# A change to a kernel

A Trainium2 kernel in Tile. Each change is traced through the code before it is run; then its result is given, and at the end why.

## The inputs

From the reference program:

~~~python
D_MODEL = 1024
BATCH = 1
SEQ = 256
DEPTH = 4
CTX_LEN = 256
GRID_W = 64
N_MIXERS = 3
N_DA = (DEPTH + 2) // 3
N_SW = (DEPTH + 1) // 3
N_SSD = DEPTH // 3
N_MOD = 6
NORM_EPS = 1e-6
ROPE_THETA = 10000.0
NEG_INF = -1e30
DA_HEADS = 8
DA_HEAD_DIM = 64
DA_WIDTH = 2 * DA_HEADS * DA_HEAD_DIM
DA_SCALE = DA_HEAD_DIM ** -0.5
DA_Q_BLOCK = 128
SW_HEADS = 16
SW_KV_HEADS = 4
SW_GROUP = SW_HEADS // SW_KV_HEADS
SW_HEAD_DIM = 64
SW_Q_WIDTH = SW_HEADS * SW_HEAD_DIM
SW_KV_WIDTH = SW_KV_HEADS * SW_HEAD_DIM
SW_WINDOW = 128
SW_BLOCK = 128
SW_SCALE = SW_HEAD_DIM ** -0.5
SSD_INNER = 2 * D_MODEL
SSD_HEAD_DIM = 64
SSD_HEADS = SSD_INNER // SSD_HEAD_DIM
SSD_GROUPS = 4
SSD_HPG = SSD_HEADS // SSD_GROUPS
SSD_STATE = 128
SSD_CONV = 5
SSD_CHUNK = 128
SSD_BC = SSD_GROUPS * SSD_STATE
SSD_CONV_CH = SSD_INNER + 2 * SSD_BC
SSD_IN = SSD_INNER + SSD_CONV_CH + 2 * SSD_HEADS
FFN_HIDDEN = -(-8 * D_MODEL // (3 * 256)) * 256
kernel_name = 'hybrid_interleaved_diffusion_trunk'
def setup_inputs(seed: int = 0) -> dict:
    key = jax.random.key(seed)
    ks = jax.random.split(key, 24)
    def nrm(k, shape, scale):
        return jax.random.normal(k, shape, jnp.float32) * scale
    D = D_MODEL
    dt0 = jnp.exp(jax.random.uniform(ks[20], (N_SSD, 2, SSD_HEADS), jnp.float32,
                                     minval=math.log(1e-3), maxval=math.log(1e-1)))
    return {
        'x': nrm(ks[0], (BATCH, SEQ, D), 1.0),
        'c': nrm(ks[1], (BATCH, D), 1.0),
        'ctx': nrm(ks[2], (BATCH, CTX_LEN, D), 1.0),
        'c_ctx': nrm(ks[3], (D,), 1.0),
        'ada_w': nrm(ks[4], (DEPTH, D, N_MOD * D), 0.5 * D ** -0.5),
        'ada_b': nrm(ks[5], (DEPTH, N_MOD * D), 0.02),
        'norm_g': 1.0 + nrm(ks[6], (DEPTH, 4, D), 0.05),
        'ffn_w_in': nrm(ks[7], (DEPTH, D, 2 * FFN_HIDDEN), D ** -0.5),
        'ffn_w_out': nrm(ks[8], (DEPTH, FFN_HIDDEN, D), FFN_HIDDEN ** -0.5),
        'da_w_qkv': nrm(ks[9], (N_DA, D, 3 * DA_WIDTH), D ** -0.5),
        'da_w_o': nrm(ks[10], (N_DA, DA_WIDTH, D), DA_WIDTH ** -0.5),
        'da_lambda': nrm(ks[11], (N_DA, 4, DA_HEAD_DIM), 0.1),
        'da_subln': 1.0 + nrm(ks[12], (N_DA, 2 * DA_HEAD_DIM), 0.05),
        'sw_w_qkv': nrm(ks[13], (N_SW, D, SW_Q_WIDTH + 2 * SW_KV_WIDTH), D ** -0.5),
        'sw_w_o': nrm(ks[14], (N_SW, SW_Q_WIDTH, D), SW_Q_WIDTH ** -0.5),
        'sw_sink': nrm(ks[15], (N_SW, SW_HEADS), 0.5),
        'ssd_w_in': nrm(ks[16], (N_SSD, D, SSD_IN), D ** -0.5),
        'ssd_conv_w': nrm(ks[17], (N_SSD, SSD_CONV, SSD_CONV_CH), SSD_CONV ** -0.5),
        'ssd_conv_b': nrm(ks[18], (N_SSD, SSD_CONV_CH), 0.02),
        'ssd_a_log': jnp.log(jax.random.uniform(ks[19], (N_SSD, 2, SSD_HEADS), jnp.float32, minval=1.0, maxval=16.0)),
        'ssd_dt_bias': dt0 + jnp.log(-jnp.expm1(-dt0)),
        'ssd_d_skip': 1.0 + nrm(ks[21], (N_SSD, SSD_HEADS), 0.1),
        'ssd_norm': 1.0 + nrm(ks[22], (N_SSD, SSD_INNER), 0.05),
        'ssd_w_out': nrm(ks[23], (N_SSD, SSD_INNER, D), SSD_INNER ** -0.5),
    }
def setup_inputs(seed=0):
    import zlib
    import numpy as np
    out = dict(_drawn_inputs(seed))
    spreads = {}
    factors = {'sw_sink': 8.0, 'ssd_conv_b': 7.923, 'ssd_d_skip': 8.0, 'ssd_norm': 4.151}
    for name, (base, spread) in spreads.items():
        noise = np.random.default_rng([zlib.crc32(name.encode()), seed]).standard_normal(out[name].shape)
        drawn = base * np.exp(spread * noise) if base else spread * noise
        out[name] = __import__('jax').numpy.asarray(drawn.astype(out[name].dtype))
    for name, factor in factors.items():
        out[name] = (out[name] * factor).astype(out[name].dtype)
    return out
~~~

## The kernel

This version passes the check below. Parts that the changes do not touch are left out, as marked.

~~~python
import itertools
import math
from contextlib import ExitStack, nullcontext
import numpy as np
import concourse.bass as bass
import concourse.tile as tile
from concourse import mybir
F32 = mybir.dt.float32
F32R = mybir.dt.float32r
I32 = mybir.dt.int32
AF = mybir.ActivationFunctionType
AL = mybir.AluOpType
AX = mybir.AxisListType
P = 128
D = 1024
KD = D // P
NT = 512
HALF = 256
# ... lines 19 to 24 left out
def f32(ap):
    return ap.bitcast(F32)
# ... lines 27 to 79 left out
def host_inputs(x, c, ctx, c_ctx, ada_w, ada_b, norm_g, ffn_w_in, ffn_w_out, da_w_qkv, da_w_o, da_lambda, da_subln, sw_w_qkv, sw_w_o, sw_sink,
# ... lines 81 to 98 left out
    a["fout0"] = np.stack([block_rows(ffn_w_out[i][: 2 * P], 2, 512)[0] for i in range(DEPTH)])
    a["fout1"] = np.stack([block_rows(ffn_w_out[i][2 * P :], 4, 256) for i in range(DEPTH)])
    for k, v in CONST_ARR.items():
        a["cst_" + k] = v
    nd = da_w_qkv.shape[0]
    a["daqk"] = np.stack(
# ... lines 105 to 109 left out
    a["dav"] = np.stack([pack_cols(da_w_qkv[j][:, 2 * D :], 256) for j in range(nd)])
    a["dao"] = np.stack([pack_cols(da_w_o[j], P) for j in range(nd)])
# ... lines 112 to 114 left out
    a["swqk"] = pack_cols(np.concatenate([sw[:, D : D + 256], q], axis=1), P)
    a["swv"] = pack_cols(sw[:, D + 256 :], 256)
    a["swo"] = pack_cols(so.reshape(4, 4, 64, D).transpose(1, 0, 2, 3).reshape(D, D), P)
    a["sink"] = np.ascontiguousarray(np.broadcast_to(sw_sink[0].reshape(1, 16), (P, 16)))
    w = ssd_w_in[0]
    z, xs, bm, cm, dt = np.split(w, [2 * D, 4 * D, 4 * D + 512, 4 * D + 1024], axis=1)
    cols = []
    for g in range(4):
        r, n = slice(512 * g, 512 * (g + 1)), slice(P * g, P * (g + 1))
        cols += [bm[:, n], cm[:, n], xs[:, r], z[:, r]]
    a["ssi"] = pack_cols(np.concatenate(cols, axis=1), P)
# ... lines 126 to 129 left out
    a["ssdtp"] = np.ascontiguousarray(np.stack([ssd_dt_bias[0].reshape(64), ssd_a_log[0].reshape(64)], axis=1))
    a["ssng"] = np.ascontiguousarray(
        np.stack([fm(ssd_norm[0]), fm(np.repeat(ssd_d_skip[0], 64))], axis=1)
# ... lines 133 to 138 left out
class Trunk:
# ... lines 140 to 148 left out
    ENG_GATE = ENG_SSQ = ENG_YO = 'vector'
    ENG_CD = 'gpsimd'
    ENG_MADD = 'vector'
    ACTTAP = 0
    SUMO = 7
    SUMH = (4, 2, 1)
    SUMOX = 6
    SUMHX = (4, 2)
# ... lines 157 to 171 stand in the diff
        self.tc, self.nc, self.ins, self.outs = tc, tc.nc, ins, outs
        self.layers = layers
        self.ctx = ctx
        pool = lambda n, **k: ctx.enter_context(tc.tile_pool(name=n, bufs=1, **k))
        self.main = pool("main")
        self.ps = pool("ps", space=bass.MemoryType.PSUM)
        self.dram = pool("dram", space=bass.MemoryType.DRAM)
        self.hs = None
        self.uid = 0
        self.poolw = set()
        self.wq, self.wloaded, self.wpos = [], {}, 0
        self.adaq = []
        self.adapend = []
    def t(self, shape, tag, bufs=1, dt=F32, pool=None):
        self.uid += 1
        return (pool or self.main).tile(list(shape), dt, tag=tag, name=f"{tag}_{self.uid}", bufs=bufs)
    def early(self):
        return self.tc.high_priority(self.EVP) if self.EVP else nullcontext()
    def psum(self, tag, w=512):
        self.uid += 1
        bufs = self.PSB[tag]
        return self.ps.tile([P, w], F32, tag=tag, name=f"{tag}_{self.uid}", bufs=bufs)
    def spec(self, key, ap, kc, w):
        if key[0] == "fin" and key[2] < self.POOLN or key[0] in ("daqk", "swqk") and len(self.wq) - self.mix0 < self.POOLM:
            self.poolw.add(len(self.wq))
        if key[0] == "ssi" and (len(self.wq) - self.mix0) % 10 in self.POOLS:
            self.poolw.add(len(self.wq))
        self.wq.append((key, ap, kc, w))
    def load_w(self, n):
        key, ap, kc, w = self.wq[n]
        nc = self.nc
        raw = self.t([P, kc, w], "wr", self.WR)
        h = self.t([P, kc, w], "wh", self.WB, F32R)
        l = self.t([P, kc, w], "wl", self.WB, F32R)
        nc.sync.dma_start(out=raw, in_=ap.rearrange("p (k n) -> p k n", k=kc))
        nc.scalar.activation(h, raw, AF.Copy)
        eng = nc.gpsimd if n in self.poolw or self.POOLCONV and n % self.POOLCONV == 0 else nc.vector
        eng.tensor_tensor(out=l, in0=raw, in1=f32(h), op=AL.subtract)
        self.wloaded[n] = W(h, l, kc, w)
    def next_w(self, key):
        n = self.wpos
        self.wpos += 1
        assert self.wq[n][0] == key, (self.wq[n][0], key)
        for m in range(n, min(len(self.wq), n + 1 + self.LOOK)):
            if m not in self.wloaded:
                self.load_w(m)
        if n % self.ADA_EVERY == 0:
            self.ada_step()
        return self.wloaded.pop(n) if m != n else self.wloaded[n]
    def lin(self, out, parts, c, ah, al, s):
        mm = self.nc.tensor.matmul
        a, b = s
        todo = [(wt, kw, ka) for wt, ks in parts for kw, ka in enumerate(ks)]
        for j, (wt, kw, ka) in enumerate(todo):
            wh = wt.h[:, kw, c * P : (c + 1) * P]
            wl = wt.l[:, kw, c * P : (c + 1) * P]
            mm(out, wh, ah[ka][:, a:b], start=j == 0, stop=False)
            mm(out, wh, al[ka][:, a:b], start=False, stop=False)
            mm(out, wl, ah[ka][:, a:b], start=False, stop=j == len(todo) - 1)
# ... lines 231 to 233 left out
    def ada_part(self, i, s, q):
        nc = self.nc
        if q == 0:
            self.adaps = self.psum("ad")
        for t in range(4 * q, 4 * q + 4):
            raw = self.t([P, 2, 512], "wr", self.WR)
            nc.sync.dma_start(out=raw, in_=self.ins["adaw"][i, s, t].rearrange("p (b n) -> p b n", b=2))
            k = t // 2
            for b in range(2):
                g = 64 * (t % 2) + 32 * b
                nc.tensor.matmul(
                    self.adaps[g : g + 32, :], self.act[:, k, :], raw[:, b, :], start=k == 0, stop=k == KD - 1,
                    skip_group_check=True, tile_position=(0, g),
                )
        if q == 3:
            ev = self.t([P, 512], "adaev", 1)
            nc.scalar.activation(ev, self.adaps, AF.Copy)
            self.adapend.append((i, s, ev))
    def ada_finish(self):
        nc = self.nc
        tt = nc.vector.tensor_tensor
# ... lines 255 to 259 left out
        for j in (2 * s, 2 * s + 1):
            m = self.m[i][j]
            bias = self.adab[:, i, 8 * j : 8 * j + 8].rearrange("p (q f) -> p q f", q=2)
# ... lines 263 to 267 left out
            if n is not None:
                if j in (1, 4):
                    nc.vector.tensor_scalar(out=m, in0=m, scalar1=1.0, scalar2=None, op0=AL.add)
                tt(out=m, in0=m, in1=self.ng[:, i, n, :].unsqueeze(2).to_broadcast([P, KD, 2]), op=AL.mult)
    def ada_step(self):
        if self.adapend:
            self.ada_finish()
        if self.adaq:
            self.ada_part(*self.adaq.pop(0))
    def ada_flush(self, i, j):
        upto = (i, j // 2)
        while self.adaq and self.adaq[0][:2] <= upto:
            self.ada_part(*self.adaq.pop(0))
        while self.adapend and self.adapend[0][:2] <= upto:
            self.ada_finish()
    def rsqrt(self, y, x, n):
        nc = self.nc
        tt, ts = nc.vector.tensor_tensor, nc.vector.tensor_scalar
        xh = self.t([P, n], f"rs_xh{n}", 2)
        a = self.t([P, n], f"rs_a{n}", 2)
        ts(out=y.bitcast(I32), in0=x.bitcast(I32), scalar1=-0.5, scalar2=1597463007.0, op0=AL.mult, op1=AL.add)
        ts(out=xh, in0=x, scalar1=-0.5, scalar2=None, op0=AL.mult)
        for _ in range(3):
            tt(out=a, in0=y, in1=y, op=AL.mult)
            tt(out=a, in0=a, in1=xh, op=AL.mult)
            nc.vector.scalar_tensor_tensor(out=y, in0=a, scalar=1.5, in1=y, op0=AL.add, op1=AL.mult)
    def stat(self, groups, div=D):
        nc = self.nc
        n = len(groups)
        ps = self.psum("sm")
        for j, chunks in enumerate(groups):
            for t in range(2):
                c = 2 * j + t
                for k, q in enumerate(chunks):
# ... lines 302 to 307 left out
        nc.vector.tensor_scalar(out=x, in0=ps[:, : 2 * n], scalar1=1.0 / div, scalar2=EPS, op0=AL.mult, op1=AL.add)
        self.rsqrt(y, x, 2 * n)
        r = self.psum("sm")
# ... lines 311 to 313 left out
    def gated(self, f, src, gate, s):
        nc = self.nc
        a, b = STREAMS[s]
        si = 0 if s == "c" else 1
        if f % 4 == 0:
            self.sq = self.t([P, 4, HALF], "sq", 2)
            self.sqs = [] if f == 0 else self.sqs
        q = self.sq[:, f % 4, :]
        nc.scalar.activation(q, src, AF.Square)
        nc.scalar.activation(self.o[f][:, a:b], src, AF.Identity, scale=gate[:, f, si : si + 1])
        if 0 < f <= (self.SUMO if self.hidden else self.SUMOX):
            getattr(nc, self.ENG_OACC).tensor_tensor(out=self.sqs[0], in0=self.sqs[0], in1=q, op=AL.add)
        else:
            self.sqs.append(q)
    def wide(self, t, k0, n, s):
        a, b = STREAMS[s]
        return t[:, k0 : k0 + n, a:b]
# ... lines 331 to 373 stand in the diff
        self.oall = self.t([P, KD, NT], "o")
        cut = lambda t: [t[:, k, :] for k in range(KD)]
        self.u = cut(self.uhall), cut(self.ulall)
        self.o = cut(self.oall)
    def ffn_specs(self, i):
        def fin(p):
            for j in range(sum(IN_PARTS[:p]), sum(IN_PARTS[: p + 1])):
                for x in range(2):
                    self.spec(("fin", i, j, x), self.ins["fin"][i, j, x], KD, P)
        def fout(p):
            for t in range(2 if p == 0 else 4):
                if p == 0:
                    self.spec(("fout", i, p, t), self.ins["fout0"][i, t], 2, 512)
                else:
                    self.spec(("fout", i, p, t), self.ins["fout1"][i, p - 1, t], 4, 256)
# ... lines 389 to 396 left out
    def ffn(self, i, u, streams, pool, gate, after):
# ... lines 398 to 401 left out
        def unit(j, wg, wu, s):
            a, b = s
            w = b - a
            pg, pu = self.psum("mm"), self.psum("sc")
            self.lin(pg[:, :w], [(wg, range(KD))], 0, u[0], u[1], s)
            self.lin(pu[:, :w], [(wu, range(KD))], 0, u[0], u[1], s)
            sg = self.t([P, NT], "sg", 2, pool=pool)
            hd = self.t([P, NT], "hd", 2, pool=pool)
            with self.early():
                nc.scalar.activation(sg[:, :w], pg[:, :w], AF.Silu)
                nc.vector.tensor_tensor(out=hd[:, :w], in0=pu[:, :w], in1=sg[:, :w], op=AL.mult)
            hh, hl = hid[j]
            nc.scalar.activation(hh[:, a:b], hd[:, :w], AF.Copy)
            nc.vector.tensor_tensor(out=hl[:, a:b], in0=hd[:, :w], in1=f32(hh[:, a:b]), op=AL.subtract)
        def fin(js, order):
            ws = []
            for j in js:
                hid[j] = tuple(self.t([P, NT], "hid", HID_TILES, F32R, pool=pool) for _ in range(2))
                ws.append((j, self.next_w(("fin", i, j, 0)), self.next_w(("fin", i, j, 1))))
# ... lines 421 to 427 left out
        def out(ps, blocks, c, s):
            ah = {k: hid[k][0] for _, kk in blocks for k in kk}
            al = {k: hid[k][1] for _, kk in blocks for k in kk}
            self.lin(ps, blocks, c, ah, al, s)
        def fout(p):
            a, b = full
            f = 0
            for t in range(2 if p == 0 else 4):
                wt = self.next_w(("fout", i, p, t))
                for c in range(wt.w // P):
                    ps = self.psum("mm")
                    out(ps[:, : b - a], [(wt, ks(p))], c, full)
                    if p == 0:
                        nc.scalar.activation(o[f][:, a:b], ps[:, : b - a], AF.Copy)
                    else:
                        nc.vector.tensor_tensor(out=o[f][:, a:b], in0=ps[:, : b - a], in1=o[f][:, a:b], op=AL.add)
# ... lines 444 to 452 left out
        self.ada_flush(i, 5)
        wa = [self.next_w(("fout", i, n - 2, t)) for t in range(4)]
        wb = [self.next_w(("fout", i, n - 1, t)) for t in range(4)]
        for s in streams:
            a, b = STREAMS[s]
            for t in range(4):
                for c in range(2):
                    f = 2 * t + c
                    ps = self.psum("mm")
                    out(ps[:, :HALF], [(wa[t], ks(n - 2)), (wb[t], ks(n - 1))], c, (a, b))
# ... lines 463 to 469 stand in the diff
        nc.scalar.activation(t, src, AF.Copy, scale=scale)
        rot = self.psum("sm")
        nc.tensor.matmul(rot[:, :HALF], self.cst["rot"], t, start=True, stop=True)
# ... lines 473 to 496 stand in the diff
        mm = nc.tensor.matmul
        for tt in range(a // P, b // P):
            ps = self.psum("mm")
            tk = slice(tt * P, (tt + 1) * P)
            for k in range(KD):
                wt, kw = wv[k // 4], k % 4
                mm(ps[:, :HALF], u[0][k][:, tk], wt.h[:, kw, :], start=k == 0, stop=False)
                mm(ps[:, :HALF], u[1][k][:, tk], wt.h[:, kw, :], start=False, stop=False)
                mm(ps[:, :HALF], u[0][k][:, tk], wt.l[:, kw, :], start=False, stop=k == KD - 1)
# ... lines 506 to 512 stand in the diff
        mm(out, lh, rl, start=False, stop=False)
        mm(out, ll, rh, start=False, stop=last)
    def h_spill(self):
        nc = self.nc
        if self.hs is None:
            self.hs = self.dram.tile([P, KD, NT], F32, name="hspill")
        for x, y in (STREAMS["c"], STREAMS["l"]):
            nc.sync.dma_start(out=self.hs[:, :, x:y], in_=self.hall[:, :, x:y])
        return self.t([P, KD * NT], "h")
    def h_reload(self):
        self.h_new()
        for x, y in (STREAMS["c"], STREAMS["l"]):
            self.nc.sync.dma_start(out=self.hall[:, :, x:y], in_=self.hs[:, :, x:y])
    def carve(self, scr, *sizes):
# ... lines 527 to 530 left out
        assert off <= KD * NT
        return out
    def att_split(self, a, uo, ks, streams):
        nc = self.nc
        for s in streams:
            x, y = STREAMS[s]
            for k in ks:
                nc.scalar.activation(uo[0][k][:, x:y], a[k][:, x:y], AF.Copy)
                nc.vector.tensor_tensor(
                    out=uo[1][k][:, x:y], in0=a[k][:, x:y], in1=f32(uo[0][k][:, x:y]), op=AL.subtract
                )
    def att_out(self, key, uo, streams, gate, after):
        ws = [self.next_w((key, f)) for f in range(KD)]
        for s in streams:
            x, y = STREAMS[s]
            for f in range(KD):
                ps = self.psum("mm")
# ... lines 548 to 550 left out
    def da_specs(self, i):
        j = i // 3
        for g in range(4):
            for c in range(4):
                self.spec(("daqk", i, g, (c + 2) % 4), self.ins["daqk"][j, 4 * g + (c + 2) % 4], KD, P)
            for c in range(2):
                self.spec(("dav", i, g, c), self.ins["dav"][j, g, :, 1024 * c : 1024 * (c + 1)], 4, 256)
        for f in range(KD):
            self.spec((("dao", i), f), self.ins["dao"][j, f], KD, P)
    def da_lambda(self, i):
# ... lines 561 to 564 left out
        nc.sync.dma_start(out=lp, in_=self.ins["lam"][:, j])
# ... lines 566 to 571 left out
        nc.vector.tensor_tensor(out=neg, in0=sm[:, 1:2], in1=sm[:, 0:1], op=AL.subtract)
        nc.vector.tensor_scalar(out=neg, in0=neg, scalar1=-lam_init, scalar2=None, op0=AL.add)
        g = self.t([P, 1], "sublng", 1)
        sl = self.t([P, 1], "sublnr", 1)
        nc.sync.dma_start(out=sl, in_=self.ins["subln"][:, j : j + 1])
        nc.vector.tensor_scalar(out=g, in0=sl, scalar1=1.0 - lam_init, scalar2=None, op0=AL.mult)
        return neg, g
    def da_head(self, hq, q, k, v, s, neg, pt4, pool):
        nc = self.nc
        a, b = STREAMS[s]
        nk = NT if s == "l" else HALF
        wth = self.t([P, 4, HALF], "wth", 1, F32R, pool=pool)
        wtl = self.t([P, 4, HALF], "wtl", 1, F32R, pool=pool)
        for qt in range(2):
            tk = slice(a + qt * P, a + (qt + 1) * P)
# ... lines 587 to 596 stand in the diff
                pt.append(p)
            nc.vector.reciprocal(out=sm, in_=sm)
            nc.vector.tensor_tensor(out=sm[:, 1:2], in0=sm[:, 1:2], in1=neg, op=AL.mult)
            p0, p1 = pt[0][:, :nk], pt[1][:, :nk]
            nc.vector.tensor_scalar(out=p0, in0=p0, scalar1=sm[:, 0:1], scalar2=None, op0=AL.mult)
            nc.vector.scalar_tensor_tensor(out=p0, in0=p1, scalar=sm[:, 1:2], in1=p0, op0=AL.mult, op1=AL.add)
            tp = self.psum("sm")
            for kt in range(nk // P):
                nc.tensor.transpose(tp[:, kt * P : (kt + 1) * P], p0[:, kt * P : (kt + 1) * P], self.cst["ident"])
            src = tp[:, :nk].rearrange("p (k q) -> p k q", q=P)
            dh = wth[:, : nk // P, qt * P : (qt + 1) * P]
            dl = wtl[:, : nk // P, qt * P : (qt + 1) * P]
            nc.scalar.activation(dh, src, AF.Copy)
            nc.vector.tensor_tensor(out=dl, in0=src, in1=f32(dh), op=AL.subtract)
        ps = self.psum("sm")
        hc = slice(hq * P, (hq + 1) * P)
        n = nk // P
        for kt in range(n):
            self.mm3(
                ps[:, :HALF], v[0][:, kt, hc], v[1][:, kt, hc], wth[:, kt, :], wtl[:, kt, :],
                first=kt == 0, last=kt == n - 1,
            )
        return ps
    def da_mixer(self, i, u, streams, pool, gate, after):
        nc = self.nc
        neg, gs = self.da_lambda(i)
        scr = self.h_spill()
        pts = self.carve(scr, NT, NT, NT, NT)
        pt4 = itertools.cycle(pts)
# ... lines 626 to 633 stand in the diff
                wq = [self.next_w(("daqk", i, g, c)) for c in range(2)]
# ... lines 635 to 650 stand in the diff
                uo = self.u
                self.att_split(on, uo, range(6), streams)
            for s in streams:
                x, y = STREAMS[s]
                os_, sq = [], []
                sqg = self.t([P, 4, HALF], "sq", 2)
                for hq in range(2):
                    ps = self.da_head(hq, q[hq], k[hq], v, s, neg, pt4, pool)
                    oc = on[2 * g + hq][:, x:y]
                    nc.scalar.activation(oc, ps[:, :HALF], AF.Copy)
                    sqt = sqg[:, hq, :]
                    nc.scalar.activation(sqt, oc, AF.Square)
                    os_.append(oc)
                    sq.append(sqt)
                for oc, rb in zip(os_, self.stat([[q] for q in sq], 128)):
# ... lines 666 to 669 left out
        self.ada_flush(i, 2)
        self.att_out(("dao", i), uo, streams, gate, after)
    def sw_specs(self, i):
        for c in range(4):
            self.spec(("swqk", i, c), self.ins["swqk"][c], KD, P)
        for c in range(2):
            self.spec(("swv", i, c), self.ins["swv"][0, :, 1024 * c : 1024 * (c + 1)], 4, 256)
        for c in range(4, 10):
# ... lines 678 to 684 stand in the diff
        wt = self.t([P, 4, HALF], "swt", 2, pool=pool)
        mx = self.t([P, 2], "mx", 3)
        sm = self.t([P, 2], "sm", 3)
        es = self.t([P, 2], "es", 3)
        pt = []
# ... lines 690 to 696 stand in the diff
            nc.vector.tensor_reduce(out=mx[:, qt : qt + 1], in_=ps[:, :nk], axis=AX.X, op=AL.max, negate=True)
            nc.vector.tensor_tensor(
                out=mx[:, qt : qt + 1], in0=mx[:, qt : qt + 1], in1=nsink[:, head : head + 1], op=AL.min
            )
            p = next(pt4)
            nc.scalar.activation(p[:, :nk], ps[:, :nk], AF.Exp, bias=mx[:, qt : qt + 1], accum_out=sm[:, qt : qt + 1])
            pt.append(p)
        nc.scalar.activation(es, mx, AF.Exp, bias=sink[:, head : head + 1])
        nc.vector.tensor_tensor(out=sm, in0=sm, in1=es, op=AL.add)
        nc.vector.reciprocal(out=sm, in_=sm)
        for qt in range(2):
            p = pt[qt]
            nc.vector.tensor_scalar(out=p[:, :nk], in0=p[:, :nk], scalar1=sm[:, qt : qt + 1], scalar2=None, op0=AL.mult)
            tp = self.psum("sm")
            for kt in range(nk // P):
                nc.tensor.transpose(tp[:, kt * P : (kt + 1) * P], p[:, kt * P : (kt + 1) * P], self.cst["ident"])
            nc.scalar.activation(
                wt[:, : nk // P, qt * P : (qt + 1) * P], tp[:, :nk].rearrange("p (k q) -> p k q", q=P), AF.Copy
            )
        return wt
    def sw_mixer(self, i, u, streams, pool, gate, after):
        nc = self.nc
        sink = self.t([P, 16], "sink")
        nsink = self.t([P, 16], "nsink")
        nc.sync.dma_start(out=sink, in_=self.ins["sink"])
        nc.vector.tensor_scalar(out=nsink, in0=sink, scalar1=-1.0, scalar2=None, op0=AL.mult)
        scr = self.h_spill()
# ... lines 724 to 745 stand in the diff
            for s in streams:
                a, b = STREAMS[s]
                n = 4 if s == "l" else 2
                for c in range(2):
                    ps = self.psum("sm")
# ... lines 751 to 757 stand in the diff
                                start=kt == 0, stop=kt == n - 1, tile_position=(0, 64 * hr), skip_group_check=True,
                            )
                    nc.scalar.activation(o[2 * g + c][:, a:b], ps[:, :HALF], AF.Copy)
                if g == 3:
                    self.att_split(o, uo, (6, 7), s)
        self.h_reload()
        self.ada_flush(i, 2)
        self.att_out(("swo", i), uo, streams, gate, after)
    def ssd_specs(self, i):
        self.spec(("ssdt", i), self.ins["ssdt"], KD, 64)
        for g in range(4):
            for n in (6, 7, 8, 9, 0, 1, 2, 3, 4, 5) if g == 0 else range(10):
                self.spec(("ssi", i, g, n), self.ins["ssi"][10 * g + n], KD, P)
        for g in range(4):
            for t in range(4):
                self.spec(("sso", i, g, t), self.ins["sso"][g, t], 4, 256)
    def conv_silu(self, ps, ci, dst, s, pool):
# ... lines 775 to 779 left out
        nc.scalar.activation(
            xp[:, s0:s1, 2 : 2 + HALF], ps[:, : ns * HALF].rearrange("p (s t) -> p s t", s=ns), AF.Copy
# ... lines 782 to 785 left out
        nc.scalar.activation(
            acc, xp[:, s0:s1, 0:HALF], AF.Identity, scale=tap(0), bias=self.cbt[:, ci : ci + 1]
        )
        if self.ACTTAP:
            tm = self.t([P, 2, HALF], "cw", 5, pool=pool)[:, :ns]
            nc.scalar.activation(tm, xp[:, s0:s1, 4 : 4 + HALF], AF.Copy, scale=tap(4))
            nc.gpsimd.tensor_tensor(out=acc, in0=acc, in1=tm, op=AL.add)
        for j in range(1, 5 - self.ACTTAP):
            nc.vector.scalar_tensor_tensor(
                out=acc, in0=xp[:, s0:s1, j : j + HALF], scalar=tap(j), in1=acc, op0=AL.mult, op1=AL.add
# ... lines 796 to 798 left out
        nc.vector.scalar_tensor_tensor(
            out=dst[:, a:b].rearrange("p (s t) -> p s t", s=ns), in0=th, scalar=1.0, in1=acc, op0=AL.add, op1=AL.mult
        )
    def ssd_params(self, pool):
# ... lines 803 to 807 left out
        for t, n in ((self.cwt, "sscw"), (self.cbt, "sscb"), (self.dtp, "ssdtp"), (self.sng, "ssng")):
            nc.gpsimd.dma_start(out=t, in_=self.ins[n])
# ... lines 810 to 820 left out
    def ssd_dt(self, ps, pool):
        nc = self.nc
        tt, ts, stt = nc.vector.tensor_tensor, nc.vector.tensor_scalar, nc.vector.scalar_tensor_tensor
# ... lines 824 to 827 left out
        nc.scalar.activation(e, e, AF.Exp, scale=-1.0)
# ... lines 829 to 831 left out
        tt(out=e, in0=e, in1=q, op=AL.mult)
        tt(out=q, in0=e, in1=e, op=AL.mult)
# ... lines 834 to 841 left out
        for src, dst in ((v, self.dtt), (e, at)):
# ... lines 843 to 858 left out
        tt(out=self.wst, in0=totv, in1=self.acs, op=AL.subtract)
        nc.scalar.activation(self.wst, self.wst, AF.Exp)
        tt(out=self.wst, in0=self.wst, in1=self.dtt, op=AL.mult)
# ... lines 862 to 871 left out
        tt(out=self.rows[64:], in0=rows[64:], in1=f32(self.rows[64:]), op=AL.subtract)
    def ssd_core(self, g, hf, bc, xf, sc, pool):
        nc = self.nc
        tt, ts, stt = nc.vector.tensor_tensor, nc.vector.tensor_scalar, nc.vector.scalar_tensor_tensor
        bfm, cfm = bc
        ident = self.cst["ident"]
        h0 = 8 * g + 4 * hf
# ... lines 879 to 975 left out
    def ssd_mixer(self, i, u, streams, pool, mgate, after):
# ... lines 977 to 979 left out
        sc = dict(zip(("btok", "cbu", "cbl", "xtok", "st"), self.carve(scr, NT, NT, NT, 2 * NT, 3 * NT)))
# ... lines 981 to 1006 left out
        for g in range(4):
# ... lines 1008 to 1010 left out
            dst = bc + xg
            ci = [16 + g, 20 + g] + [4 * g + n for n in range(4)]
            sq = self.t([P, 4, HALF], "sq", 2)
# ... lines 1014 to 1050 left out
            for n in range(4, 6):
                chunk(nw(n), dst[n], ci[n], "b")
# ... lines 1053 to 1057 left out
            self.ssd_core(g, 1, bc, xg[2:], sc, pool)
# ... lines 1059 to 1065 left out
        def load_y(g, j):
            for n in range(4):
                y = self.t([P, NT], "cw", 5, pool=pool)
                nc.sync.dma_start(out=y, in_=ys[4 * g + n])
                nc.scalar.activation(yh[4 * j + n], y, AF.Copy)
                nc.vector.tensor_tensor(out=yl[4 * j + n], in0=y, in1=f32(yh[4 * j + n]), op=AL.subtract)
        for g in range(2):
            load_y(g, g)
            for t in range(4):
                wt = self.next_w(("sso", i, g, t))
                for c in range(2):
                    f = 2 * t + c
                    ps = self.psum("mm")
                    self.lin(ps, [(wt, range(4 * g, 4 * g + 4))], c, yh, yl, STREAMS["b"])
                    if g == 0:
                        nc.scalar.activation(o[f], ps, AF.Copy)
                    else:
                        nc.vector.tensor_tensor(out=o[f], in0=ps, in1=o[f], op=AL.add)
        for g in (2, 3):
            load_y(g, g - 2)
        self.ada_flush(i, 2)
        wa = [self.next_w(("sso", i, 2, t)) for t in range(4)]
        wb = [self.next_w(("sso", i, 3, t)) for t in range(4)]
        for s in streams:
            a, b = STREAMS[s]
            for t in range(4):
                for c in range(2):
                    f = 2 * t + c
                    ps = self.psum("mm")
                    self.lin(ps[:, :HALF], [(wa[t], range(0, 4)), (wb[t], range(4, 8))], c, yh, yl, (a, b))
                    nc.vector.tensor_tensor(out=o[f][:, a:b], in0=ps[:, :HALF], in1=o[f][:, a:b], op=AL.add)
                    self.gated(f, o[f][:, a:b], mgate, s)
            after(s)
    def setup(self):
        nc, ins = self.nc, self.ins
        cv = self.t([P, KD, 2], "cv")
        self.adab = self.t([P, DEPTH, 48], "adab")
        self.ng = self.t([P, DEPTH, 4, KD], "ng")
        nc.sync.dma_start(out=cv, in_=ins["cv"])
        self.cst = {}
        self.consts("base", self.main)
        self.act = self.t([P, KD, 32], "act")
        nc.vector.memset(self.act, 0.0)
        nc.scalar.activation(self.act[:, :, 0:2], cv, AF.Silu)
        self.m = {}
# ... lines 1111 to 1122 stand in the diff
            off += w
    def h_new(self):
        self.hall = self.t([P, KD, NT], "h")
        self.h = [self.hall[:, k, :] for k in range(KD)]
    def run(self):
        self.setup()
        for i, mix, ff in self.layers:
            self.mix0 = len(self.wq)
            if mix:
                getattr(self, ("da_specs", "sw_specs", "ssd_specs")[i % 3])(i)
            if ff:
# ... lines 1134 to 1146 stand in the diff
            self.hidden = len(streams) == 2
            nxt = self.layers[n + 1][0] if n + 1 < len(self.layers) else None
            if mix:
                with self.tc.tile_pool(name=f"mix{i}", bufs=1) as pool:
                    def after(s):
                        self.residual(s)
                        self.ada_flush(i, 4)
                        self.prenorm(m[3], m[4], s)
                    self.consts("ssd" if i % 3 == 2 else "att", pool)
                    getattr(self, ("da_mixer", "sw_mixer", "ssd_mixer")[i % 3])(i, u, streams, pool, m[2], after)
            if nxt is not None:
                self.ada_begin(nxt)
            if ff:
                with self.tc.tile_pool(name=f"ffn{i}", bufs=1) as pool:
                    def after2(s):
                        self.residual(s)
                        if nxt is not None:
                            self.ada_flush(nxt, 1)
                            self.prenorm(self.m[nxt][0], self.m[nxt][1], s)
# ... lines 1166 to 1171 left out
    def store(self, s):
        x, y = STREAMS[s]
        if self.outs["out"].shape[2] == HALF:
# ... lines 1175 to 1177 left out
        for k in range(KD):
            self.nc.sync.dma_start(out=self.outs["out"][:, k, x - z : y - z], in_=self.h[k][:, x:y])
def build(tc, ins, outs, layers=tuple((i, True, True) for i in range(DEPTH))):
    with ExitStack() as ctx:
        Trunk(ctx, tc, ins, outs, layers).run()
def kernel(**inputs):
# ... lines 1184 to 1187 left out
    ins = {
        k[3:]: nc.dram_tensor(k, v.shape, mybir.dt.from_np(v.dtype), kind="ExternalInput").ap()
        for k, v in arrays.items()
    }
    outs = {"out": nc.dram_tensor("out_0_dram", (P, KD, HALF), F32, kind="ExternalOutput").ap()}
    with tile.TileContext(nc) as tc:
        build(tc, ins, outs)
# ... lines 1195 to 1197 left out
~~~

## The check

Each version is built for the chip and then run in the instruction-level simulator with its race detector on. The run must end, and the outputs must be finite and agree with the reference within bounds. A version can fail by a data race, a semaphore race, a deadlock, NaN or inf, wrong values, a read of memory that it has not written, or a refusal by the build. The simulator fills memory that was never written with NaN and refuses most reads of bytes that still belong to an earlier tile. Tile gives a tile its slot at its first write; tiles of one tag take their slots in the order in which the code first writes them, while other ready work may be reordered; a deadlock over slots is found when the kernel is built.

## Change 1, to the kernel above

~~~diff
--- before.py
+++ after.py
@@ -157,15 +157,23 @@
     RW = 4
     SW = 4
     UW = 1
-    UMODE = 8
+    UWS = 2
+    HLATE = 3
+    UMODES = (0, 1, 2, 3)
+    FIRST = {'c': (0, 1, 2), 'l': (3, 4, 5)}
     HPOOL = ()
+    HPOOLX = (0, 4)
+    RWX = 2
+    SWX = 2
     POOLN = 0
     POOLM = 0
     POOLS = ()
     EVP = 0
     POOLCONV = 1
-    QK = 8
-    SWQK = 8
+    QL = 2
+    SWQ = 4
+    PAIR = 1
+    ENG_STACK = 'sync'
     VT = 2
     PSB = {"mm": 3, "sc": 2, "sm": 2, "ad": 1}
     def __init__(self, ctx, tc, ins, outs, layers):
@@ -331,43 +339,43 @@
     def residual(self, s):
         nc = self.nc
         (r,) = self.stat([self.sqs])
-        n = self.RW
+        n, pool = (self.RW, self.HPOOL) if self.hidden else (self.RWX, self.HPOOLX)
         for j in range(0, KD, n):
             o, h = self.wide(self.oall, j, n, s), self.wide(self.hall, j, n, s)
             nc.vector.tensor_tensor(out=o, in0=o, in1=r.unsqueeze(1).to_broadcast([P, n, HALF]), op=AL.mult)
-            getattr(nc, "gpsimd" if j in self.HPOOL else "vector").tensor_tensor(out=h, in0=h, in1=o, op=AL.add)
-    def prenorm(self, shift, scale, s):
-        nc = self.nc
-        si = 0 if s == "c" else 1
+            getattr(nc, "gpsimd" if j in pool else "vector").tensor_tensor(out=h, in0=h, in1=o, op=AL.add)
+    def normed(self, s, n):
+        nc = self.nc
         sq = [self.t([P, 4, HALF], "sq", 2) for _ in range(2)]
-        n = self.SW
-        for j in range(0, KD, n):
-            nc.scalar.activation(sq[j // 4][:, j % 4 : j % 4 + n, :], self.wide(self.hall, j, n, s), AF.Square)
+        w, sums = (self.SW, self.SUMH) if self.hidden else (self.SWX, self.SUMHX)
+        for j in range(0, KD, w):
+            nc.scalar.activation(sq[j // 4][:, j % 4 : j % 4 + w, :], self.wide(self.hall, j, w, s), AF.Square)
         cut = [q[:, k, :] for q in sq for k in range(4)]
-        for n in self.SUMH if self.hidden else self.SUMHX:
-            x = sq[1] if n == 4 else sq[0][:, n:]
-            nc.vector.tensor_tensor(out=sq[0][:, :n], in0=sq[0][:, :n], in1=x[:, :n], op=AL.add)
-            cut = cut[:n]
+        for c in sums:
+            x = sq[1] if c == 4 else sq[0][:, c:]
+            nc.vector.tensor_tensor(out=sq[0][:, :c], in0=sq[0][:, :c], in1=x[:, :c], op=AL.add)
+            cut = cut[:c]
         (r,) = self.stat([cut])
-        n = self.UW
         for j in range(0, KD, n):
             o, h = self.wide(self.oall, j, n, s), self.wide(self.hall, j, n, s)
-            uh, ul = self.wide(self.uhall, j, n, s), self.wide(self.ulall, j, n, s)
             nc.vector.tensor_tensor(out=o, in0=h, in1=r.unsqueeze(1).to_broadcast([P, n, HALF]), op=AL.mult)
-            if j < self.UMODE:
-                for k in range(n):
-                    nc.scalar.activation(
-                        o[:, k], o[:, k], AF.Identity, scale=scale[:, j + k, si : si + 1], bias=shift[:, j + k, si : si + 1]
-                    )
-                nc.scalar.activation(uh, o, AF.Copy)
+            yield j
+    def modulate(self, shift, scale, s, j, n, act=range(KD)):
+        nc = self.nc
+        si = 0 if s == "c" else 1
+        o = self.wide(self.oall, j, n, s)
+        uh, ul = self.wide(self.uhall, j, n, s), self.wide(self.ulall, j, n, s)
+        for k in range(n):
+            g, h = scale[:, j + k, si : si + 1], shift[:, j + k, si : si + 1]
+            if j + k in act:
+                nc.scalar.activation(o[:, k], o[:, k], AF.Identity, scale=g, bias=h)
             else:
-                for k in range(n):
-                    nc.vector.tensor_scalar(
-                        out=o[:, k], in0=o[:, k], scalar1=scale[:, j + k, si : si + 1],
-                        scalar2=shift[:, j + k, si : si + 1], op0=AL.mult, op1=AL.add,
-                    )
-                nc.scalar.activation(uh, o, AF.Copy)
-            nc.vector.tensor_tensor(out=ul, in0=o, in1=f32(uh), op=AL.subtract)
+                nc.vector.tensor_scalar(out=o[:, k], in0=o[:, k], scalar1=g, scalar2=h, op0=AL.mult, op1=AL.add)
+        nc.scalar.activation(uh, o, AF.Copy)
+        nc.vector.tensor_tensor(out=ul, in0=o, in1=f32(uh), op=AL.subtract)
+    def prenorm(self, shift, scale, s):
+        for j in self.normed(s, self.UW):
+            self.modulate(shift, scale, s, j, self.UW)
     def work_tiles(self):
         self.uhall = self.t([P, KD, NT], "uh", dt=F32R)
         self.ulall = self.t([P, KD, NT], "ul", dt=F32R)
@@ -463,7 +471,19 @@
                     nc.vector.tensor_tensor(out=o[f][:, a:b], in0=ps[:, :HALF], in1=o[f][:, a:b], op=AL.add)
                     self.gated(f, o[f][:, a:b], gate, s)
             after(s)
-    def rope(self, src, hh, hl, scale):
+    def stack(self, src, dst, kind, scale, cols):
+        nc = self.nc
+        a, b, lo = (t[:, cols] for t in dst)
+        nc.scalar.activation(a, src, AF.Copy, scale=scale)
+        nc.scalar.activation(b[64:], src[64:], AF.Copy, scale=scale)
+        if scale == 1.0:
+            nc.vector.tensor_tensor(out=lo, in0=src, in1=f32(a), op=AL.subtract)
+        else:
+            nc.vector.scalar_tensor_tensor(out=lo, in0=src, scalar=scale, in1=f32(a), op0=AL.mult, op1=AL.subtract)
+        dma = getattr(nc, self.ENG_STACK).dma_start
+        dma(out=f32(a[64:]), in_=f32(lo[:64] if kind == "q" else a[:64]))
+        dma(out=f32(b[:64]), in_=f32(lo[64:] if kind == "q" else b[64:]))
+    def rope(self, src, scale):
         nc = self.nc
         t = self.t([P, HALF], "v", 4)
         u = self.t([P, HALF], "v", 4)
@@ -473,24 +493,32 @@
         getattr(nc, self.ENG_ROPE).tensor_tensor(out=t, in0=t, in1=self.cst["cos"], op=AL.mult)
         nc.vector.tensor_tensor(out=u, in0=rot[:, :HALF], in1=self.cst["sin"], op=AL.mult)
         nc.vector.tensor_tensor(out=u, in0=u, in1=t, op=AL.add)
-        nc.scalar.activation(hh, u, AF.Copy)
-        nc.vector.tensor_tensor(out=hl, in0=u, in1=f32(hh), op=AL.subtract)
-    def ctx_split(self, src, hh, hl, scale):
-        nc = self.nc
-        nc.scalar.activation(hh, src, AF.Copy, scale=scale)
-        if scale == 1.0:
-            nc.vector.tensor_tensor(out=hl, in0=src, in1=f32(hh), op=AL.subtract)
-        else:
-            nc.vector.scalar_tensor_tensor(out=hl, in0=src, scalar=scale, in1=f32(hh), op0=AL.mult, op1=AL.subtract)
-    def qk_chunk(self, wt, u, dst, scale, s):
+        return u
+    def qk_chunk(self, wt, u, dst, kind, s):
         a, b = STREAMS[s]
+        scale = 0.125 if kind == "q" else 1.0
         ps = self.psum("mm")
         self.lin(ps[:, : b - a], [(wt, range(KD))], 0, u[0], u[1], (a, b))
-        with self.early():
-            if s != "l":
-                self.ctx_split(ps[:, :HALF], dst[0][:, :HALF], dst[1][:, :HALF], scale)
-            if s != "c":
-                self.rope(ps[:, b - a - HALF : b - a], dst[0][:, HALF:NT], dst[1][:, HALF:NT], scale)
+        if s != "l":
+            self.stack(ps[:, :HALF], dst, kind, scale, slice(0, HALF))
+        if s != "c":
+            self.stack(self.rope(ps[:, b - a - HALF : b - a], scale), dst, kind, 1.0, slice(HALF, NT))
+    def qk_tiles(self, tag, n, pool):
+        lo = (tag, n) if tag[-1] == "k" else ("ql", self.QL)
+        return [
+            self.t([P, NT], t, m, F32R, pool=pool) for t, m in ((tag, n), (tag, n), lo)
+        ]
+    def scores(self, outs, q, k, heads, tk, nk):
+        mm = self.nc.tensor.matmul
+        for o, m in zip(outs, heads):
+            mm(o, q[m][:, tk], k[m][:, :nk], start=True, stop=False)
+        for o, m in zip(outs, heads):
+            r = slice(64 * m, 64 * m + 64)
+            mm(o, q[m][r, tk], k[2][r, :nk], start=False, stop=True)
+    def ctx_split(self, src, hh, hl):
+        nc = self.nc
+        nc.scalar.activation(hh, src, AF.Copy)
+        nc.vector.tensor_tensor(out=hl, in0=src, in1=f32(hh), op=AL.subtract)
     def v_tokens(self, wv, u, dst, s):
         nc = self.nc
         a, b = STREAMS[s]
@@ -506,7 +534,7 @@
             if dst[1] is None:
                 nc.scalar.activation(dst[0][:, tt, :], ps[:, :HALF], AF.Copy)
             else:
-                self.ctx_split(ps[:, :HALF], dst[0][:, tt, :], dst[1][:, tt, :], 1.0)
+                self.ctx_split(ps[:, :HALF], dst[0][:, tt, :], dst[1][:, tt, :])
     def mm3(self, out, lh, ll, rh, rl, first=True, last=True):
         mm = self.nc.tensor.matmul
         mm(out, lh, rh, start=first, stop=False)
@@ -587,10 +615,12 @@
             mx = self.t([P, 2], "mx", 3)
             sm = self.t([P, 2], "sm", 3)
             pt = []
-            for m in range(2):
-                r = slice(64 * m, 64 * m + 64)
-                ps = self.psum("sc")
-                self.mm3(ps[:, :nk], q[0][r, tk], q[1][r, tk], k[0][r, :nk], k[1][r, :nk])
+            pss = [self.psum("sc") for _ in range(2)]
+            if self.PAIR:
+                self.scores([ps[:, :nk] for ps in pss], q, k, range(2), tk, nk)
+            for m, ps in enumerate(pss):
+                if not self.PAIR:
+                    self.scores([ps[:, :nk]], q, k, [m], tk, nk)
                 nc.vector.tensor_reduce(out=mx[:, m : m + 1], in_=ps[:, :nk], axis=AX.X, op=AL.max, negate=True)
                 p = next(pt4)
                 nc.scalar.activation(p[:, :nk], ps[:, :nk], AF.Exp, bias=mx[:, m : m + 1], accum_out=sm[:, m : m + 1])
@@ -626,8 +656,8 @@
         on = self.o
         want_ctx = "c" in streams
         for g in range(4):
-            k = [[self.t([P, NT], "qk", self.QK, F32R, pool=pool) for _ in range(2)] for _ in range(2)]
-            q = [[self.t([P, NT], "qk", self.QK, F32R, pool=pool) for _ in range(2)] for _ in range(2)]
+            k = [self.qk_tiles("dk", 6, pool) for _ in range(2)]
+            q = [self.qk_tiles("dq", 4, pool) for _ in range(2)]
             v = [self.t([P, 4, 256], "vt", self.VT, F32R, pool=pool) for _ in range(2)]
             if g == 0:
                 wk = [self.next_w(("daqk", i, g, 2 + c)) for c in range(2)]
@@ -635,16 +665,16 @@
                 wv = [self.next_w(("dav", i, g, c)) for c in range(2)]
                 for s in "cl":
                     for c in range(2):
-                        self.qk_chunk(wk[c], u, k[c], 1.0, s)
+                        self.qk_chunk(wk[c], u, k[c], "k", s)
                     if s in streams:
                         for c in range(2):
-                            self.qk_chunk(wq[c], u, q[c], 0.125, s)
+                            self.qk_chunk(wq[c], u, q[c], "q", s)
                     self.v_tokens(wv, u, v, s)
             else:
                 for c in range(2):
-                    self.qk_chunk(self.next_w(("daqk", i, g, 2 + c)), u, k[c], 1.0, "b")
+                    self.qk_chunk(self.next_w(("daqk", i, g, 2 + c)), u, k[c], "k", "b")
                 for c in range(2):
-                    self.qk_chunk(self.next_w(("daqk", i, g, c)), u, q[c], 0.125, "b" if want_ctx else "l")
+                    self.qk_chunk(self.next_w(("daqk", i, g, c)), u, q[c], "q", "b" if want_ctx else "l")
                 wv = [self.next_w(("dav", i, g, c)) for c in range(2)]
                 self.v_tokens(wv, u, v, "b")
             if g == 3:
@@ -678,7 +708,7 @@
             self.spec(("swqk", i, c), self.ins["swqk"][c], KD, P)
         for f in range(KD):
             self.spec((("swo", i), f), self.ins["swo"][f], KD, P)
-    def sw_head(self, head, r, q, k, s, sink, nsink, pt4, pool):
+    def sw_head(self, head, hr, q, k, s, sink, nsink, pt4, pool):
         nc = self.nc
         a, b = STREAMS[s]
         nk = NT if s == "l" else HALF
@@ -690,7 +720,7 @@
         for qt in range(2):
             tk = slice(a + qt * P, a + (qt + 1) * P)
             ps = self.psum("sc")
-            self.mm3(ps[:, :nk], q[0][r, tk], q[1][r, tk], k[0][r, :nk], k[1][r, :nk])
+            self.scores([ps[:, :nk]], q, k, [hr], tk, nk)
             if s == "l":
                 kb = slice(HALF + (1 - qt) * P, HALF + (2 - qt) * P)
                 nc.vector.tensor_tensor(out=ps[:, kb], in0=ps[:, kb], in1=self.cst[f"band{qt}"], op=AL.add)
@@ -724,22 +754,22 @@
         pt4 = itertools.cycle(self.carve(scr, NT, NT, NT, NT))
         o = self.o
         v = self.t([P, 4, 256], "swv", 1, pool=pool)
-        k = [[self.t([P, NT], "swk", 4, F32R, pool=pool) for _ in range(2)] for _ in range(2)]
+        k = [self.qk_tiles("swk", 6, pool) for _ in range(2)]
         for g in range(4):
-            q = [[self.t([P, NT], "qk", self.SWQK, F32R, pool=pool) for _ in range(2)] for _ in range(2)]
+            q = [self.qk_tiles("swq", self.SWQ, pool) for _ in range(2)]
             if g == 0:
                 wk = [self.next_w(("swqk", i, c)) for c in range(2)]
                 wq = [self.next_w(("swqk", i, 2 + c)) for c in range(2)]
                 wv = [self.next_w(("swv", i, c)) for c in range(2)]
                 for s in streams:
                     for c in range(2):
-                        self.qk_chunk(wk[c], u, k[c], 1.0, s)
+                        self.qk_chunk(wk[c], u, k[c], "k", s)
                     for c in range(2):
-                        self.qk_chunk(wq[c], u, q[c], 0.125, s)
+                        self.qk_chunk(wq[c], u, q[c], "q", s)
                     self.v_tokens(wv, u, (v, None), s)
             else:
                 for c in range(2):
-                    self.qk_chunk(self.next_w(("swqk", i, 2 + 2 * g + c)), u, q[c], 0.125, "b")
+                    self.qk_chunk(self.next_w(("swqk", i, 2 + 2 * g + c)), u, q[c], "q", "b")
             if g == 3:
                 uo = self.u
                 self.att_split(o, uo, range(6), streams)
@@ -751,7 +781,7 @@
                     for hr in range(2):
                         kv = 2 * c + hr
                         r = slice(64 * hr, 64 * hr + 64)
-                        wt = self.sw_head(4 * kv + g, r, q[c], k[c], s, sink, nsink, pt4, pool)
+                        wt = self.sw_head(4 * kv + g, hr, q[c], k[c], s, sink, nsink, pt4, pool)
                         for kt in range(n):
                             nc.tensor.matmul(
                                 ps[r, :HALF], v[:, kt, 64 * kv : 64 * kv + 64], wt[:, kt, :],
@@ -1111,12 +1141,11 @@
         self.h_new()
         h = self.hall
         nc.scalar.dma_start(out=h[:, :, 0:HALF], in_=ins["h0"][:, :, 0:HALF])
-        nc.scalar.dma_start(out=h[:, :, HALF:NT], in_=ins["h0"][:, :, HALF:NT])
         nc.scalar.dma_start(out=self.adab, in_=ins["adab"])
         nc.scalar.dma_start(out=self.ng, in_=ins["ng"])
     def consts(self, name, pool):
         t = self.t([P, CONST_ARR[name].shape[1]], "cst_" + name, pool=pool)
-        self.nc.gpsimd.dma_start(out=t, in_=self.ins["cst_" + name])
+        (self.nc.gpsimd if name == "base" else self.nc.sync).dma_start(out=t, in_=self.ins["cst_" + name])
         off = 0
         for k, w in CONST_COLS[name]:
             self.cst[k] = t[:, off : off + w]
@@ -1134,13 +1163,24 @@
                 self.ffn_specs(i)
         first = self.layers[0][0]
         self.ada_begin(first)
-        self.ada_flush(first, 1)
         self.work_tiles()
         u = self.u
         m = self.m[first]
-        self.hidden = False
+        self.hidden = True
+        for _ in self.normed("c", 4):
+            pass
+        for n in range(self.HLATE):
+            self.ada_part(*self.adaq.pop(0))
+        self.nc.sync.dma_start(out=self.hall[:, :, HALF:NT], in_=self.ins["h0"][:, :, HALF:NT])
+        self.ada_flush(first, 1)
         for s in ("c", "l"):
-            self.prenorm(m[0], m[1], s)
+            if s == "l":
+                for _ in self.normed(s, 4):
+                    pass
+            for n in self.FIRST[s]:
+                self.load_w(n)
+            for j in range(0, KD, self.UWS):
+                self.modulate(m[0], m[1], s, j, self.UWS, self.UMODES)
         for n, (i, mix, ff) in enumerate(self.layers):
             m = self.m[i]
             streams = ["l"] if i == DEPTH - 1 else ["c", "l"]
~~~

### Trace

1. The hunks in order.
- Constants: `UMODE`, `QK` and `SWQK` go. New are `UWS`, `HLATE`, `UMODES`, `FIRST`, `HPOOLX`, `RWX`, `SWX`, `QL`, `SWQ`, `PAIR` and `ENG_STACK`.
- `residual`: width and pool choice depend on `self.hidden`; it touches `oall` and `hall`.
- `prenorm` is cut into the generator `normed` (tag "sq", PSUM "sm", `oall`) and `modulate` (`oall`, `uhall`, `ulall`).
- `stack`, `rope`, `qk_chunk`, `qk_tiles`, `scores`: three F32R tiles per chunk under tags "dk", "dq", "swk", "swq", "ql", plus two SBUF-to-SBUF DMAs per `stack` call; `ctx_split` loses its scale.
- `da_head`, `sw_head` and both mixers use the new layout and PSUM tag "sc".
- `setup`/`consts`: the latent half of h0 is loaded later, and non-base constants load on sync.
- `run`: the first prenorm is interleaved with ada parts and weight loads.

2. Residual and statistics. With `hidden` false (layer 3) n = 2, so j = 0, 2, 4, 6, and j = 0 and 4 add on gpsimd. Both operands, `h` and `o`, are SBUF, so the engine's lack of PSUM access does not matter. The multiply that reads the PSUM value `r` stays on vector, with one PSUM input. In `normed`, w = 2 gives sq[0][:,0:2], sq[0][:,2:4], then sq[1] likewise: all eight chunks are written before the sums. `SUMHX` = (4, 2): sq[0] += sq[1], then columns 0:2 += 2:4, and `cut` has two entries. With `SUMH` the last c = 1 gives x = sq[0][:,1:], adds its first entry, and leaves one chunk. Every chunk is counted once.

3. Is the generator run to its end? `prenorm` iterates it with n = 1 and modulates chunk j just after `o` for j is written. In `run`, `for _ in self.normed("c", 4): pass` writes o chunks 0..3 and 4..7. Then `modulate` takes j = 0, 2, 4, 6 with n = 2; chunks 0..3 go to scalar and 4..7 to vector with the same mult and add. All eight are written to `uh` and `ul`. The streams use disjoint columns, so normed("l") does not disturb c.

4. Start-up order. normed("c") reads hall columns 0:256, still loaded in `setup`. Columns 256:512 are loaded on sync before normed("l") in code, so a read-after-write dependence exists. Three `ada_part` calls take the first three queue entries. `ada_part` opens the accumulator at q == 0 and evacuates at q == 3, and `ada_flush(first, 1)` runs the rest of part (first, 0) and then `ada_finish`, before `modulate` reads m[0] and m[1]. The body of `ada_begin` is not printed, but `m = self.m[first]` was read in the old code before any other creator than `ada_begin` or the flush, and `ada_finish` itself looks up `self.m[i][j]` rather than making it in a printed line.

5. Weights. `load_w(0..2)` then `load_w(3..5)`: the queue for DA starts daqk 2, 3, 0, 1, dav 0, 1, which are six entries. Could these early loads run out of "wh"/"wl" slots? The old path called `next_w` six times before any `qk_chunk`, creating 0..5 and the lookahead in the same order, and wk, wq, wv are all held together for both streams. The new path creates the same sequence, earlier. `next_w` skips members of `wloaded`, so nothing loads twice. The extra "wr" users, the ada parts, release their slot by matmuls that need `act` and the "ad" accumulator. No cycle appears.

6. `stack` values. For a q chunk: `a` = rounded src on all 128 partitions, `b[64:]` = rounded src[64:], `lo` = src − a. Then a[64:] ← lo[:64], b[:64] ← lo[64:]. So a = [qh0; ql0] and b = [ql1; qh1]. For k: a = [kh0; kh0], b = [kh1; kh1], and lo keeps [kl0; kl1]. `scores`: the first matmul over 128 rows gives qh·kh + ql·kh. The second, rows 64m..64m+63, takes q[m][r] = qh_m against k[2][r] = kl_m. The sum is the old three terms. Does lo read a[64:] after it has been overwritten? The subtract comes before the DMA in code and the overlap is a write-after-read that Tile orders; the DMA that reads `lo` or `a[:64]` is a tracked read-after-write.

7. Scale. Context q: a = round(0.125·src), lo = 0.125·src − a by `scalar_tensor_tensor`. Rope q: scaled in the first Copy, then `stack` with 1.0. With s = "b", ps[:, :256] is context and ps[:, 256:512] is rope; with s = "l" the rope slice is ps[:, 0:256]. In layer 3 the q context columns stay unwritten, but tk starts at 256, so they are not read.

8. DMA legality. Both sides are bitcast to F32, 64 partitions by 256 elements. The Trainium skill's DMA page says a float32r destination always casts and casts are for GpSimd only; the bitcast makes this a plain same-type copy, legal on sync. PSUM is not touched. The source and destination partitions are disjoint. One doubt remains: a matmul operand typed F32R now has bytes written by an F32-typed DMA. Those bytes were rounded by an F32R output earlier (`lo`, `a`, `b`), so the values are right. The Trainium skill does not say whether a builder checks the writer's type.

9. Slots. Two k chunks × 3 = 6 "dk"; q: 2 × 2 = 4 "dq" and 2 "ql". For SW: 6 "swk", 4 "swq", 2 "ql". First writes go a, b, lo per chunk, in code order. In g = 1 the new "dk" tiles wait for g = 0's score matmuls, which depend on nothing later. `lo` of q is released after its DMAs. No tile of a group needs a seventh slot.

10. Space. SW: 12 tiles of 2 KiB before (4 + 8) and 12 now. DA: 8 before, 12 now, so 8 KiB more. Its printed tiles become 24 + 8 (vt) + 8 (wth, wtl) = 40 KiB; SW's printed ones are 24 + 4 + 8 = 36 KiB plus the same att constants. `WB`, `WR` and `HID_TILES` are not printed, so the total cannot be formed.

11. PSUM in `da_head`. `pss` takes both "sc" slots; the order is full o0, full o1, half o0, half o1. The o0 and o1 groups lie in different banks, so one start does not clear the other's bits. The two row halves (rows 0-63 and 64-127) write different banks. Within a bank, a 128-row matmul is followed by a 64-row one. The PSUM page warns about different row tiles of one tiling mode in one bank; here one matmul has 128 rows and the other 64, so the two are not in one tiling mode. Each reduce waits for its own stop matmul. Exp releases both slots before the next qt.

12. `sw_head`: hr replaces r; q[c] and k[c] hold kv heads 2c + hr at partitions 64·hr, matching `scores` with [hr]. The band add follows the stopped group. `r` is still defined for the output matmul.

13. Remaining. `ctx_split` keeps a caller in `v_tokens` with three arguments, which matches. Constants on sync are ordinary tracked writes; sync also carries weights, but Tile schedules both with their waits.

14. Weighing. No printed line gives a fault. The riskiest new access is the DMA into `a[64:]`, a tile being read for `lo` and later by the matmul; the order subtract, then DMA, then `scores` on the same tracked tile closes it. What is left is the unseen space total with 8 KiB more in DA and the builder's view of F32 writes under F32R reads. The forecast is a pass.

Verdict before the run: it passes the check (chance of passing: 82 in 100).

### Result

The version passed the check.

## Why change 1 passed

A near version was refused by the build:

~~~text
ValueError: only gpsimd can initiate dmas that cast (dtypes that differ, or float32r to float32r), but attempted to cast in_=AP(tensor=Tile(name='dk_77_315', shape=VecI64([128, 512]), dtype=dt.float32r, base_partition=0, manual_sbuf_range=None, manual_base_name=None, donated_from=None), offset=0, ap=[[512, 64], [1, 256]], const_val=None, runtime_checks=(), dep_tracking_offset=None) to out=AP(tensor=Tile(name='dk_77_315', shape=VecI64([128, 512]), dtype=dt.float32r, base_partition=0, manual_sbuf_range=None, manual_base_name=None, donated_from=None), offset=32768, ap=[[512, 64], [1, 256]], const_val=None, runtime_checks=(), dep_tracking_offset=None)
[cut]
~~~

From that version to this one:

~~~diff
--- before.py
+++ after.py
@@ -482,6 +482,6 @@
             nc.vector.scalar_tensor_tensor(out=lo, in0=src, scalar=scale, in1=f32(a), op0=AL.mult, op1=AL.subtract)
         dma = getattr(nc, self.ENG_STACK).dma_start
-        dma(out=a[64:], in_=lo[:64] if kind == "q" else a[:64])
-        dma(out=b[:64], in_=lo[64:] if kind == "q" else b[64:])
+        dma(out=f32(a[64:]), in_=f32(lo[:64] if kind == "q" else a[:64]))
+        dma(out=f32(b[:64]), in_=f32(lo[64:] if kind == "q" else b[64:]))
     def rope(self, src, scale):
         nc = self.nc
~~~

The new layout stacks the high and low parts of each q head and repeats the high part of each k head. Two DMAs in `stack` therefore move bytes between partition halves of tiles typed `F32R`.

The easiest place to break is their type. The DMA page says a float32r destination always casts, and only GpSimd may cast, while `ENG_STACK` is `'sync'`. The lines `dma(out=f32(a[64:]), in_=f32(lo[:64] if kind == "q" else a[:64]))` and its twin for `b[:64]` present both sides as F32, so it is a plain copy.

The near version differs only in those two calls. Its message names a `dk` tile, source offset 0, destination offset 32768 = 64 · 512, with 64 partitions of 256 elements. That is `a[:64]` into `a[64:]` for a k chunk.

The values hold too. For q, `a` becomes [qh0; ql0] and `b` becomes [ql1; qh1]. For k, both halves hold kh0 or kh1, and `k[2]` keeps [kl0; kl1]. The full matmul gives qh·kh + ql·kh. `mm(o, q[m][r, tk], k[2][r, :nk], start=False, stop=True)` adds qh·kl, the three terms of the old `mm3`. Tile orders the subtract, the DMA and the matmul from their accesses to the same tiles.

On a chip. No chip run of this version is shown, and a pass in the simulator leaves that open.

The trace in hindsight. The forecast was right. Step 8 decided it: it applied the cast rule to the bitcast operands, as the near version's refusal confirms; step 6 closed the values.

Step 12 is false in "hold kv heads 2c + hr at partitions 64·hr": that fits only the high part of `q[c][hr]` and `k[c][2]`. `q[c][hr]` carries its low part in the other half, and `k[c][hr]` repeats its high part in both halves, as step 6 had it.

The pass settles step 8's doubt about F32 writes under F32R reads, and step 10's unformed space total. Step 4 rested on the unprinted `ada_begin`, and step 5 on unprinted slot counts and lookahead; their conclusions match the result.

To carry over. When a change adds a DMA on sync over tiles typed float32r, check that both sides are bitcast to F32, and that the bytes moved were already rounded by a float32r output.
